# A change to a kernel

A Trainium2 kernel in Tile. Each change is traced through the code before it is run; then its result is given, and at the end why.

## The inputs

From the reference program:

~~~python
D_MODEL = 2048
BATCH = 1
SEQ = 256
DEPTH = 1
DIFF_HEADS = 8
DIFF_D = 64
NSA_HEADS = 8
NSA_KV = 2
NSA_GROUP = NSA_HEADS // NSA_KV
NSA_DK = 128
NSA_DV = 128
CMP_LEN = 32
CMP_STRIDE = 16
CMP_HIDDEN = 256
SLC_LEN = 64
SLC_TOPK = 16
WINDOW = 512
N_BUCKETS = 32
MAX_DISTANCE = 128
D_FF = 5632
CONV_W = 3
Q_BLOCK = 128
EPS = 1e-6
NEG = -1e30
FORCE = 1e30
TINY = 1e-30
DIFF_QK = DIFF_HEADS * 2 * DIFF_D
DIFF_V = DIFF_HEADS * 2 * DIFF_D
NSA_Q = NSA_HEADS * NSA_DK
NSA_K = NSA_KV * NSA_DK
NSA_V = NSA_KV * NSA_DV
N_GATES = NSA_HEADS * 3
SPLIT_SIZES = (DIFF_QK, DIFF_QK, DIFF_V, NSA_Q, NSA_K, NSA_V, NSA_K, NSA_V, NSA_K, NSA_V, N_GATES)
IN_COLS = 2 * DIFF_QK + DIFF_V + NSA_Q + 3 * (NSA_K + NSA_V) + N_GATES
MIX_WIDTH = DIFF_HEADS * 2 * DIFF_D + NSA_HEADS * NSA_DV
ATTN_WIDTH = D_MODEL // 2
HEAD_DIM = 64
N_Q_HEADS = ATTN_WIDTH // HEAD_DIM
N_KV_HEADS = 2
GROUP = N_Q_HEADS // N_KV_HEADS
KV_WIDTH = N_KV_HEADS * HEAD_DIM
WINDOW_2 = 128
BLOCK = 128
def setup_inputs(seed=0):
    out = dict(first_inputs(seed))
    for name, value in second_inputs(seed + 1).items():
        if name != "x":
            out[name + "_2"] = value
    return out
def setup_inputs(seed=0):
    import zlib
    import numpy as np
    out = dict(_drawn_inputs(seed))
    spreads = {}
    factors = {'lambda_q2': 8.0,
     'cmp_pos_k': 8.0,
     'conv_b': 5.884,
     'rnn_lb_logits_2': 8.0,
     'rnn_norm_gain_2': 3.908}
    for name, (base, spread) in spreads.items():
        noise = np.random.default_rng([zlib.crc32(name.encode()), seed]).standard_normal(out[name].shape)
        drawn = base * np.exp(spread * noise) if base else spread * noise
        out[name] = __import__('jax').numpy.asarray(drawn.astype(out[name].dtype))
    for name, factor in factors.items():
        out[name] = (out[name] * factor).astype(out[name].dtype)
    return out
~~~

## The kernel

This version passes the check below. Parts that the changes do not touch are left out, as marked.

~~~python
import math
from collections import deque
from contextlib import ExitStack
import numpy as np
import concourse.bass as bass
import concourse.tile as tile
from concourse import mybir
from concourse._compat import with_exitstack
from concourse.masks import make_identity
F32 = mybir.dt.float32
F32R = mybir.dt.float32r
U8 = mybir.dt.uint8
AF = mybir.ActivationFunctionType
ALU = mybir.AluOpType
AX = mybir.AxisListType
PSUM = bass.MemoryType.PSUM
P = 128
S = 256
D = 2048
KT = D // P
D_FF = 5632
D_FF2 = 8192
NEG = -1e30
# ... lines 24 to 29 stand in the diff
    ("pre_mix", 16), ("pre_ffn", 16), ("mix_pre2", 16), ("mlp_pre2", 16), ("subln", 1),
    ("conv_w", 3 * 88), ("conv_b", 88), ("attn_gain", 8), ("lb", 16), ("rnn_gain", 1),
    ("pos_k", 32), ("pos_v", 32),
):
# ... lines 34 to 37 left out
LEVELS = (64, 32, 16, 8, 4, 2, 1)
@with_exitstack
def tile_two_blocks(ctx, tc, x, xt, w_in, w_out, w_up, w_down, w1k, w2k, w1v, w2v, w_in2, w_out2, w_up2, w_down2,
                    cvec, lamv, tline, post1, post2, post3, post4, sinks, cmask, dist, hmask, vmask, out, dbg=None):
    nc = tc.nc
    V, A, G, T = nc.vector, nc.scalar, nc.gpsimd, nc.tensor
    def dump(name, ap):
        if dbg is not None and name in dbg:
            nc.gpsimd.dma_start(dbg[name], ap)
    con = ctx.enter_context(tc.tile_pool(name="con", bufs=1))
    big = ctx.enter_context(tc.tile_pool(name="big", bufs=1))
    wp = ctx.enter_context(tc.tile_pool(name="wp", bufs=3))
    sm = ctx.enter_context(tc.tile_pool(name="sm", bufs=4))
    acc = ctx.enter_context(tc.tile_pool(name="acc", bufs=4, space=PSUM))
    att = ctx.enter_context(tc.tile_pool(name="att", bufs=4, space=PSUM))
# ... lines 53 to 64 stand in the diff
    def psum_acc():
# ... lines 66 to 71 stand in the diff
        side.extend(steps)
        credit[1] = len(side) / over
    def pump():
        credit[0] = min(credit[0] + credit[1], 4.0)
        while side and credit[0] >= 1.0:
            credit[0] -= 1.0
            side.popleft()()
    def flush():
        while side:
            side.popleft()()
    def skewed(items):
        n = max(len(i) for i in items)
        out = []
        for i in range(len(items) + n - 1):
            for st in range(n):
                j = i - st
                if 0 <= j < len(items) and st < len(items[j]):
# ... lines 89 to 95 stand in the diff
        i0 = 0
        while i0 < len(ks):
            n = 1
            while n < gmax and i0 + n < len(ks) and ks[i0 + n] == ks[i0] + n:
                n += 1
            raw = wp.tile([P, 4 * WMAX], F32, name="raw", tag="raw")
# ... lines 102 to 116 stand in the diff
                    ahead.popleft()()
                kp = {"wh": (wp, "wh"), "wl": (wp, "wl")} if keep is None else {"wh": keep, "wl": keep}
                h, l = [kp[n_][0].tile([P, 2 * WMAX], F32R, name=n_, tag=kp[n_][1]) for n_ in ("wh", "wl")]
                r = raw[:, i * nco:(i + m) * nco]
                A.copy(h[:, :m * nco], r)
                V.tensor_tensor(l[:, :m * nco], r, h[:, :m * nco].bitcast(F32), op=ALU.subtract)
                for j in range(m):
                    yield i0 + i + j, h[:, j * nco:(j + 1) * nco], l[:, j * nco:(j + 1) * nco]
                    if main:
                        pump()
            i0 += n
    def mm_b(ps, xh, xl, kt, h, l, ntile, first, last):
        for j in range(ntile):
# ... lines 130 to 132 left out
            e = last and (j % 2 == 1 or j == ntile - 1)
            T.matmul(o, hj, xh[:, kt, :], start=f, stop=False, skip_group_check=True)
            T.matmul(o, hj, xl[:, kt, :], start=False, stop=False, skip_group_check=True)
            T.matmul(o, lj, xh[:, kt, :], start=False, stop=e, skip_group_check=True)
    def mm_a(ps, ht, lt, h, l, first, last):
        T.matmul(ps, ht, h, start=first, stop=False)
        T.matmul(ps, lt, h, start=False, stop=False)
# ... lines 140 to 152 stand in the diff
        for i, h, l in stream(w, [r[0] for r in rows], c0, nco):
            for t in range(2):
                mm_a(ps[t], rows[i][1][:, tok(t)], rows[i][2][:, tok(t)], h, l, i == 0, i == n - 1)
        for t in range(2):
            evac(t, ps[t])
    def blocks_apart(w, rows, cuts, evac, keep):
        n = len(rows)
        kept = {}
        for t in range(2):
            for c0, nco in cuts:
                ps = (psum_acc if t == 0 else psum_att)()[:, :nco]
                if t == 0:
                    parts = kept[c0] = []
                    for i, h, l in stream(w, [r[0] for r in rows], c0, nco, keep=keep):
                        parts.append((h, l))
                        mm_a(ps, rows[i][1][:, tok(t)], rows[i][2][:, tok(t)], h, l, i == 0, i == n - 1)
                else:
                    for i, (h, l) in enumerate(kept[c0]):
                        mm_a(ps, rows[i][1][:, tok(t)], rows[i][2][:, tok(t)], h, l, i == 0, i == n - 1)
                evac(t, ps, c0, nco)
    def rstd_into(r, ss, n):
        V.tensor_scalar(r, ss, 1.0 / n, EPS, op0=ALU.mult, op1=ALU.add)
        G.tensor_tensor(r, r, nhalf[:, :r.shape[1]], op=ALU.pow)
    def rstd_of(ss, n, width):
# ... lines 177 to 186 stand in the diff
        ss = sm.tile([P, 8], F32, name="ss", tag="ss")
        r = sm.tile([P, 2], F32, name="rc", tag="rc", bufs=2)
        rb = big.tile([P, S], F32, name="rb", tag="rb")
        def chunk(c):
            def f():
                if post is None:
                    for kt in (c * 2, c * 2 + 1):
                        split_evac(xh[:, kt, :], xl[:, kt, :], first[kt // 4][:, kt % 4, :], col(gain, kt))
                else:
                    ys, ry = post
                    for t in range(2):
                        xc = xs[:, t, c * S:(c + 1) * S]
                        V.scalar_tensor_tensor(xc, ys[c // 2][:, t, (c % 2) * S:(c % 2 + 1) * S], ry[t], xc,
                                               op0=ALU.mult, op1=ALU.add)
                    ps = psum_att()
                    for t in range(2):
                        for i in range(2):
                            kt = c * 2 + i
                            T.transpose(ps[:, i * S + t * P:i * S + (t + 1) * P], xs[:, t, kt * P:(kt + 1) * P], ident)
                    for i in range(2):
                        kt = c * 2 + i
# ... lines 208 to 216 stand in the diff
            for t in range(2):
                A.activation(junk[:, :512], xs[:, t, c * 512:(c + 1) * 512], AF.Square, accum_out=ss[:, t * 4 + c:t * 4 + c + 1])
        def rms():
            s2 = sm.tile([P, 2], F32, name="s2", tag="s2")
            V.tensor_reduce(s2, ss.rearrange("p (t c) -> p t c", t=2), axis=AX.X, op=ALU.add)
            rstd_into(r, s2, D)
            ps = psum_att()
            for t in range(2):
                d = sm.tile([P, P], F32, name="rd", tag="rd", bufs=2)
                V.tensor_scalar(d, ones[:, :P], r[:, t:t + 1], None, op0=ALU.mult)
# ... lines 227 to 232 stand in the diff
    def bc(ap, n):
        return ap.unsqueeze(1).to_broadcast([P, n, S])
    def half(ps):
        return ps.rearrange("p (a s) -> p a s", a=2)
    class OutProj:
        def __init__(self, pool, w, gpost):
            self.pool, self.w, self.ys = pool, w, None
            self.grow = []
            for i in range(2):
                g = pool.tile([P, 1024], F32, name="grow", tag="b4")
                nc.gpsimd.dma_start(g, gpost[:, i * 1024:(i + 1) * 1024].to_broadcast([P, 1024]))
                self.grow.append(g)
        def part(self, rows, last=False, apart=2):
            first = self.ys is None
            if first:
                self.ys = [self.pool.tile([P, 2, 512], F32, name="y", tag="b4") for _ in range(4)]
            ys, grow = self.ys, self.grow
            if not last:
                for c in range(4):
                    def evac(t, ps, c=c):
                        if first:
                            A.copy(ys[c][:, t, :], ps)
                        else:
                            V.tensor_tensor(ys[c][:, t, :], ps, ys[c][:, t, :], op=ALU.add)
                    block_a(self.w, rows, c * 512, 512, evac)
                return None
            ss = [sm.tile([P, 8], F32, name="ssy", tag=f"ssy{t}", bufs=2) for t in range(2)]
            r = []
            done = [0, 0]
            cuts = [(0, 512), (512, 512), (1024, 512), (1536, 256), (1792, 256)]
            late = cuts[-apart:]
            def evac(t, ps, c0, n):
                y = ys[c0 // 512][:, t, c0 % 512:c0 % 512 + n]
                V.tensor_tensor(y, ps, y, op=ALU.add)
                i = done[t]
                done[t] += 1
                A.activation(junk[:, :n], y, AF.Square, accum_out=ss[t][:, i:i + 1])
                if i == len(cuts) - 1:
                    s1 = sm.tile([P, 1], F32, name="s1", tag="s1")
                    V.tensor_reduce(s1, ss[t][:, :len(cuts)], axis=AX.X, op=ALU.add)
                    r.append(rstd_of(s1, D, 1)[:, 0:1])
                V.tensor_tensor(y, y, grow[c0 // 1024][:, c0 % 1024:c0 % 1024 + n], op=ALU.mult)
            for c0, n in cuts[:-apart]:
                block_a(self.w, rows, c0, n, lambda t, ps: evac(t, ps, c0, n))
            blocks_apart(self.w, rows, late, evac, (self.pool, "b4"))
            return ys, r
    def rows_of(k0, n, h, l, j0=0):
        return [(k0 + i, h[:, j0 + i, :], l[:, j0 + i, :]) for i in range(n)]
    with ExitStack() as c1:
        pb = c1.enter_context(tc.tile_pool(name="pb1", bufs=10))
        pm = c1.enter_context(tc.tile_pool(name="pm1", bufs=1))
        pw = c1.enter_context(tc.tile_pool(name="pw1", bufs=3))
        def b4(name):
            return pb.tile([P, 4, S], F32, name=name, tag="b4")
        xf = [b4("xf") for _ in range(4)]
        def load_xt(k, n):
            for g in range(k // 4, (k + n + 3) // 4):
# ... lines 290 to 328 stand in the diff
            T.matmul(ps[:, P:384], q[:, P:S], k, start=True, stop=True)
        def softmax_parts(ps, nT, mn, s, e, i0):
            for t, (o, n, b0) in enumerate(TILES):
                V.tensor_tensor_reduce(e[:, o:o + n], ps[:, o:o + n], nT[:, b0:b0 + n], 1.0, 3.0e38,
                                       ALU.add, ALU.min, mn[:, i0 + t:i0 + t + 1])
            for t, (o, n, _) in enumerate(TILES):
                A.activation(e[:, o:o + n], e[:, o:o + n], AF.Exp, bias=mn[:, i0 + t:i0 + t + 1], scale=-1.0,
                             accum_out=s[:, i0 + t:i0 + t + 1])
        def transposed(e, name):
            pt = psum_att()
            for j in range(3):
                T.transpose(pt[:, j * P:(j + 1) * P], e[:, j * P:(j + 1) * P], ident)
            eT = pw.tile([P, 384], F32, name=name, tag="eT", bufs=4)
            A.copy(eT, pt[:, :384])
            return eT
        def evac_q(dst, scale_b):
# ... lines 345 to 361 stand in the diff
                st["s"] = sm.tile([P, 4], F32, name="s", tag="s")
                st["e"] = []
                ps2 = [psum_att() for _ in range(2)]
                rows = [slice(64 * m, 64 * m + 64) for m in range(2)]
                for m in range(2):
                    T.matmul(ps2[m][:, 0:P], q[rows[m], j, 0:P], k[rows[m], j, 0:P], start=True, stop=True)
                for m in range(2):
                    T.matmul(ps2[m][:, P:384], q[rows[m], j, P:S], k[rows[m], j, :], start=True, stop=True)
                for m in range(2):
                    e = pw.tile([P, 384], F32, name="e", tag=f"e{m}", bufs=2)
                    softmax_parts(ps2[m], tt[:, j, :], st["mn"], st["s"], e, 2 * m)
                    st["e"].append(e)
            def s1():
# ... lines 375 to 399 left out
            def s3():
                pt = psum_att()
                for t in range(2):
                    T.transpose(pt[:, tok(t)], st["on"][:, tok(t)], ident)
                split_evac(dh, dl, pt[:, :S], sg8)
            return [s0, s1, s2, s3]
        kcT = pm.tile([P, 32], F32, name="kcT")
        vcb = pm.tile([P, 8, P], F32, name="vcb")
        def compress(i, kv, w1, w2, pos):
            bt = pb.tile([P, 32, 2, 16], F32, name="bt", tag="b4")
            G.memset(bt[:, :, :, 15:16], 0.0)
            for g in range(2):
                src = kv[:, 2 * i + g, :]
                win = bass.AP(tensor=src.tensor, offset=src.offset, ap=[list(src.ap[0]), [1, 32], [16, 15]])
                po_ = cv[:, _CV[pos]:_CV[pos] + 32].unsqueeze(2).to_broadcast([P, 32, 15])
                V.tensor_tensor(bt[:, :, g, 0:15], win, po_, op=ALU.add)
            bh = pb.tile([P, 32, 32], F32R, name="bh", tag="b4")
            bl = pb.tile([P, 32, 32], F32R, name="bl", tag="b4")
            btv = bt.rearrange("p l g c -> p l (g c)")
# ... lines 419 to 434 stand in the diff
            def s0():
                pt = psum_att()
                for j in range(2):
# ... lines 438 to 440 left out
            def s1():
                hT = st["hT"]
                po = psum_att()
                if i == 0:
                    for j in range(2):
                        T.matmul(po[:, :32], w2s[:, j, :], hT[:, j, :], start=j == 0, stop=j == 1)
                    V.tensor_copy(kcT, po[:, :32])
                else:
                    hr = pm.tile([P, 2, 2, 4, 16], F32, name="hr")
                    for j in range(2):
                        V.tensor_copy(hr[:, j], hT[:, j, :].rearrange("p (g c) -> p g c", g=2).unsqueeze(2)
                                      .to_broadcast([P, 2, 4, 16]))
                    hrv = hr.rearrange("p j g h c -> p j (g h c)")
                    for g in range(2):
                        for j in range(2):
# ... lines 456 to 462 stand in the diff
            ps = [psum_acc() for _ in range(3)]
            for i, h, l in stream(w_in, range(KT), c0, nco):
                mm_b(ps[:1], xh, xl, i, h, l, 2, i == 0, i == KT - 1)
                for t in range(2):
                    mm_a(ps[1 + t][:, :nco - 256], xh[:, i, tok(t)], xl[:, i, tok(t)], h[:, 256:], l[:, 256:],
                         i == 0, i == KT - 1)
            V.tensor_tensor(t_[:, 0:2, :], half(ps[0]), bc(rb, 2), op=ALU.mult)
            for t in range(2):
                A.mul(t_[:, 2 + t, :], ps[1 + t][:, :256], rc[:, t:t + 1])
                if nco > 512:
                    A.activation(gt[:, t, :], ps[1 + t][:, 256:280], AF.Sigmoid, scale=rc[:, t:t + 1])
            return t_
        pcT = pm.tile([P, 2, S], F32, name="pcT")
        def cmp_scores(nq, g):
            st = {}
            def s0():
                pc = st["pc"] = pm.tile([P, 2, 4, 16], F32, name="pc", tag="pc", bufs=2)
                ps = psum_att()
# ... lines 481 to 493 left out
            def s1():
# ... lines 495 to 510 left out
        def nsa_head(h, nq, tt, branches):
            g, j = h // 4, h % 4
            st = {"e": [], "pT": []}
            def s0():
                for bi, (kvt, _) in enumerate(branches):
# ... lines 516 to 521 left out
                    st["e"].append((e, s))
            def s1():
                for (e, s), (_, b) in zip(st["e"], branches):
# ... lines 525 to 528 left out
                    for t, (o, n, _) in enumerate(TILES):
                        V.tensor_scalar(e[:, o:o + n], e[:, o:o + n], rs[:, t:t + 1], None, op0=ALU.mult)
                    st["pT"].append(transposed(e, "pT"))
            def s2():
                po = psum_att()
                T.matmul(po[:, :S], vcb[:64, h, :], pcT[:64, g, :], start=True, stop=False)
                for i, (pT, (kvt, _)) in enumerate(zip(st["pT"], branches)):
                    v = kvt[:, 2:4, g * P:(g + 1) * P]
                    T.matmul(po[:, :S], v[:, 0, :], pT[:, 0:S], start=False, stop=False)
                    T.matmul(po[:, P:S], v[:, 1, :], pT[:, S:384], start=False, stop=i == 1)
                A.copy(mh[:, 4 + h, :], po[:, :S])
# ... lines 540 to 550 stand in the diff
            nq = b4("nq")
            block_b(w_in, 3072 + g * 512, 512, xh, xl, evac_q(nq, rbn))
            if g == 0:
                flush()
            tt = load_T(8 + 4 * g)
# ... lines 556 to 565 stand in the diff
        dump("m2", m2[:, :8].bitcast(F32))
        xh, xl, rc, rb = to_xT("pre_ffn", op.part(rows_of(4, 4, m2, m2[:, 4:]), True))
    dump("x1", xs)
    def feed_forward(pool, pa, op, groups, up, parts):
        act = {}
        def down(gs, last):
            rows = []
            for g in gs:
                rows += rows_of(4 * g, 4, *act.pop(g))
            return op.part(rows, last)
        todo = list(parts)
        for g in range(groups):
            y = up(g)
            ah = pa.tile([P, 4, S], F32R, name="ah", tag="ah")
            al = pa.tile([P, 4, S], F32R, name="al", tag="al")
            A.copy(ah, y)
            V.tensor_tensor(al, y, ah.bitcast(F32), op=ALU.subtract)
            act[g] = (ah, al)
            if len(todo) > 1 and g == todo[0][-1] + 1:
                down(todo.pop(0), False)
        return down(todo[0], True)
    with ExitStack() as c2:
        pf = c2.enter_context(tc.tile_pool(name="pf1", bufs=11))
        pa = c2.enter_context(tc.tile_pool(name="pa1", bufs=5))
        op = OutProj(pf, w_down, post2)
        def up(g):
            ab = []
            for u in range(2):
                y = pf.tile([P, 4, S], F32, name="cy", tag="b4")
                def evac(b, ps):
                    z = pf.tile([P, 2, S], F32, name="z", tag="z", bufs=3)
                    V.tensor_tensor(z, half(ps), bc(rb, 2), op=ALU.mult)
                    for i in range(2):
                        j = 2 * b + i
                        ch = u * 44 + g * 4 + j
                        w = [col("conv_w", q_ * 88 + ch) for q_ in range(3)]
                        A.activation(y[:, j, :], z[:, i, :], AF.Identity, bias=col("conv_b", ch), scale=w[2])
                        for q_ in (1, 0):
                            d = 2 - q_
                            V.scalar_tensor_tensor(y[:, j, d:], z[:, i, :S - d], w[q_], y[:, j, d:],
                                                   op0=ALU.mult, op1=ALU.add)
# ... lines 607 to 613 left out
        xh, xl, rc, rb = to_xT("mix_pre2", res)
    dump("x2", xs)
    with ExitStack() as c3:
        pb = c3.enter_context(tc.tile_pool(name="pb2", bufs=11))
        pm = c3.enter_context(tc.tile_pool(name="pm2", bufs=1))
        pw = c3.enter_context(tc.tile_pool(name="pw2", bufs=2))
        def b4(name):
            return pb.tile([P, 4, S], F32, name=name, tag="b4")
        mh = pm.tile([P, 12, S], F32R, name="mh")
        ml = pm.tile([P, 12, S], F32R, name="ml")
# ... lines 624 to 648 left out
            def f(b, ps):
                V.tensor_tensor(dst[:, 2 * b:2 * b + 2, :], half(ps), bc(sb, 2), op=ALU.mult)
            return f
        def recur(hf, fl, qr):
# ... lines 653 to 670 left out
                def f():
                    E = st[L] = b4("E")
                    bv, ev = runs(bb, L), runs(E, L)
                    ref = bv[:, :, L - 1:L].to_broadcast([P, 4 * S // (2 * L), L])
                    G.tensor_tensor(ev[:, :, L:], bv[:, :, L:], ref, op=ALU.subtract)
                    G.tensor_tensor(ev[:, :, :L], ref, bv[:, :, :L], op=ALU.subtract)
                    A.activation(E, E, AF.Exp)
                    V.tensor_tensor(ev[:, :, L:], ev[:, :, L:], runs(qr, L)[:, :, L:], op=ALU.mult)
                    V.tensor_tensor(ev[:, :, :L], ev[:, :, :L], runs(ky, L)[:, :, :L], op=ALU.mult)
                return f
            def products(L):
                def f():
                    E = st.pop(L)
                    ps = psum_att()
                    if L == P:
                        for j in range(4):
                            T.matmul(ps[:, j * P:(j + 1) * P], E[:, j, 0:P], E[:, j, P:S], start=True, stop=True)
                        A.copy(at[:, 2], ps.rearrange("p (h s) -> p h s", h=4))
                        return
                    for b in range(2):
                        for j in range(4):
                            eb = E[:, j, b * P:(b + 1) * P]
                            up = eb.rearrange("p (n l) -> p n l", l=2 * L)[:, :, L:]
                            T.matmul(ps[:, (b * 4 + j) * 64:(b * 4 + j + 1) * 64], eb, up, start=True, stop=True)
                    dst = at[:, 0:2].rearrange("p b h s -> p (b h) s")
                    src = ps.rearrange("p (m t) -> p m t", m=8)
                    if L == 64:
                        A.copy(dst[:64, :, 64:], src[:64])
                    else:
                        li = LEVELS.index(L) - 1
                        V.copy_predicated(dst.rearrange("p m (n l) -> p m n l", l=2 * L)[:, :, :, L:],
                                          hm[:, li, :].unsqueeze(1).to_broadcast([P, 8, 64])
                                          .rearrange("p m (n l) -> p m n l", l=L),
                                          src.rearrange("p m (n l) -> p m n l", l=L))
                return f
            def diagonal(b):
                def f():
                    ps = psum_att()
                    for j in range(4):
                        T.matmul(ps[:, tok(j)], ky[:, j, tok(b)], qr[:, j, tok(b)], start=True, stop=True)
                    V.copy_predicated(at[:, b], dg.unsqueeze(1).to_broadcast([P, 4, P]), ps.rearrange("p (h s) -> p h s", h=4))
                return f
            lv = (128,) + LEVELS
            steps = [gates, sums, decays(lv[0]), diagonal(0), diagonal(1)]
# ... lines 715 to 720 left out
        def window_heads(hg, qa, kd, va):
# ... lines 722 to 727 left out
            def head(i):
                h = hg * 4 + i
                d = {}
                def s0():
# ... lines 732 to 734 left out
                    rows = slice(64 * (h % 2), 64 * (h % 2) + 64)
# ... lines 736 to 746 left out
                def s1():
# ... lines 748 to 763 left out
            def end():
                mn, s = st["mn"], st["s"]
                es = sm.tile([P, 8], F32, name="es", tag="es")
                V.tensor_tensor(es.rearrange("p (i t) -> p i t", t=2), mn.rearrange("p (i t) -> p i t", t=2),
                                nsk[:, hg * 4:hg * 4 + 4].unsqueeze(2).to_broadcast([P, 4, 2]), op=ALU.subtract)
                A.activation(es, es, AF.Exp)
                V.tensor_tensor(s, s, es, op=ALU.add)
                V.reciprocal(s, s)
                sv = s.rearrange("p (i t) -> p i t", t=2)
                for t in range(2):
                    V.tensor_tensor(ao[t][:, hg * 256:(hg + 1) * 256].rearrange("p (i d) -> p i d", i=4),
                                    st["ex"].rearrange("p i (t d) -> p i t d", t=2)[:, :, t, :],
                                    sv[:, :, t:t + 1].to_broadcast([P, 4, 64]), op=ALU.mult)
            return [head(i) for i in range(4)]
        def window_out():
            def norm():
                so = sm.tile([P, 2], F32, name="so", tag="so")
                sq = sm.tile([P, 2, 2], F32, name="sq", tag="sq")
# ... lines 782 to 789 left out
                def f():
                    pt = psum_att()
                    for t in range(2):
                        T.transpose(pt[:, tok(t)], ao[t][:, j * P:(j + 1) * P], ident)
                    split_evac(mh[:, j, :], ml[:, j, :], pt[:, :S], col("attn_gain", j))
                return f
            return [norm] + [tr(j) for j in range(8)]
        def recur_out(j, at, iv, gv, dh, dl):
            st = {}
            def s0():
# ... lines 800 to 812 left out
            def s1():
# ... lines 814 to 855 left out
        ats[1], steps = recur(1, *fq)
        side_add(steps, 46)
        qa = q_block(1)
        iv = [natural(3328, AF.Copy)]
        side_add(skewed(window_heads(2, qa, kd, va) + window_heads(3, qa, kd, va)) + window_out(), 46)
        iv.append(natural(3328 + 512, AF.Copy))
        gv = [natural(4352, AF.Silu)]
        side_add(skewed([recur_out(j, ats[0], iv[0], gv[0], mh[:, 8 + j, :], ml[:, 8 + j, :]) for j in range(4)]), 16)
        gv.append(natural(4352 + 512, AF.Silu))
        flush()
        m2 = big.tile([P, KT, S], F32R, name="m2", tag="xh")
        op = OutProj(pb, w_out2, post3)
        side_add(skewed([recur_out(j, ats[1], iv[1], gv[1], m2[:, j, :], m2[:, 4 + j, :]) for j in range(4)]), 40)
        op.part(rows_of(0, 12, mh, ml))
        flush()
        dump("mh2", mh.bitcast(F32))
        dump("m22", m2[:, :8].bitcast(F32))
        xh, xl, rc, rb = to_xT("mlp_pre2", op.part(rows_of(12, 4, m2, m2[:, 4:]), True))
    dump("x3", xs)
    with ExitStack() as c4:
        pf = c4.enter_context(tc.tile_pool(name="pf2", bufs=11))
        pa = c4.enter_context(tc.tile_pool(name="pa2", bufs=5))
        op = OutProj(pf, w_down2, post4)
        def up(g):
            y = pf.tile([P, 4, S], F32, name="uy", tag="b4")
            def evac(b, ps):
                V.scalar_tensor_tensor(y[:, 2 * b:2 * b + 2, :], half(ps), 0.0, bc(rb, 2), op0=ALU.max, op1=ALU.mult)
            block_b(w_up2, g * 512, 512, xh, xl, evac)
            A.activation(y, y, AF.Square)
            return y
        ys, r = feed_forward(pf, pa, op, 16, up, ((0, 1, 2, 3), (4, 5, 6, 7), (8, 9, 10, 11), (12, 13, 14), (15,)))
        for t in range(2):
            for c in range(4):
                xc = xs[:, t, c * 512:(c + 1) * 512]
                V.scalar_tensor_tensor(xc, ys[c][:, t, :], r[t], xc, op0=ALU.mult, op1=ALU.add)
                nc.sync.dma_start(out[tok(t), c * 512:(c + 1) * 512], xc)
def _bucket(delta):
    n = np.maximum(delta, 0)
    nf = np.maximum(n, 1).astype(np.float32)
    large = 16 + (np.log(nf / np.float32(16)) / np.float32(math.log(8.0)) * np.float32(16)).astype(np.int32)
    return np.where(n < 16, n, np.minimum(large, 31))
def _lay_out(inp):
# ... lines 898 to 900 left out
    def add(a):
        cols.append(np.ascontiguousarray(a, dtype=f))
    def tiles(v):
        return v.reshape(-1, P).T
    add(tiles(g["pre_mix_norm"][0]))
    add(tiles(g["pre_ffn_norm"][0]))
    add(tiles(g["mix_pre_gain_2"][0]))
    add(tiles(g["mlp_pre_gain_2"][0]))
    add(tiles(g["diff_subln"][0]))
    for j in range(3):
        add(tiles(g["conv_w"][0, j]))
# ... lines 912 to 918 left out
    cvec = np.concatenate(cols, axis=1)
    lamv = np.stack([g["lambda_q1"][0], g["lambda_q2"][0], g["lambda_k1"][0], g["lambda_k2"][0]]).reshape(1, 256)
    delta = 128 + np.arange(P)[:, None] - np.arange(S)[None]
    tline = np.concatenate([g["rel_bias"], np.full((1, 16), NEG, f)], axis=0)[np.where(delta >= 0, _bucket(delta), 32)].transpose(2, 0, 1)
    q = np.arange(S)
    c = np.arange(16)
    cm = ((16 * c[None] + 31 <= q[:, None]) & (c[None] < 15)).astype(f)
    cmask = cm.reshape(2, P, 16).transpose(1, 0, 2)
# ... lines 927 to 931 left out
    vmask = (np.arange(P)[:, None] // 16 == np.arange(8)[None]).astype(f)
# ... lines 933 to 940 left out
def kernel(**inputs):
# ... lines 942 to 947 left out
    for i, a in enumerate(_lay_out(inputs)):
        arrays[f"in_{i}_dram"] = a
        args.append(nc.dram_tensor(f"in_{i}_dram", a.shape, _mybir.dt.from_np(a.dtype), kind="ExternalInput").ap())
    args.append(nc.dram_tensor("out_0_dram", (S, D), F32, kind="ExternalOutput").ap())
# ... lines 952 to 955 left out
~~~

## The check

Each version is built for the chip and then run in the instruction-level simulator with its race detector on. The run must end, and the outputs must be finite and agree with the reference within bounds. A version can fail by a data race, a semaphore race, a deadlock, NaN or inf, wrong values, a read of memory that it has not written, or a refusal by the build. The simulator fills memory that was never written with NaN and refuses most reads of bytes that still belong to an earlier tile. Tile gives a tile its slot at its first write; tiles of one tag take their slots in the order in which the code first writes them, while other ready work may be reordered; a deadlock over slots is found when the kernel is built.

## Change 1, to the kernel above

~~~diff
--- before.py
+++ after.py
@@ -24,6 +24,8 @@
 TINY = 1e-30
 EPS = 1e-6
 WMAX = 512
+WARM = 8
+NR = 4
 _CV = {}
 _n = 0
 for _name, _w in (
@@ -53,12 +55,13 @@
     cv = con.tile([P, NCV], F32, name="cv")
     xs = big.tile([P, 2, D], F32, name="xs")
     nc.sync.dma_start(cv[:, :KT], cvec[:, :KT])
+    ones = con.tile([P, S], F32, name="ones")
+    V.memset(ones, 1.0)
     ident = con.tile([P, P], F32, name="ident")
     make_identity(nc, ident)
     nhalf = con.tile([P, 16], F32, name="nhalf")
     G.memset(nhalf, -0.5)
-    ones = con.tile([P, S], F32, name="ones")
-    G.memset(ones, 1.0)
+    junk = con.tile([P, 512], F32, name="junk")
     def col(name, i=0):
         o = _CV[name] + i
         return cv[:, o:o + 1]
@@ -66,6 +69,10 @@
         return acc.tile([P, 512], F32, name="pacc", tag="acc")
     def psum_att():
         return att.tile([P, 512], F32, name="patt", tag="att")
+    A.copy(junk[:, :S], ones)
+    warm = psum_att()
+    for _ in range(WARM):
+        T.matmul(warm[:, :S], ones[:, :P], ones, start=True, stop=True)
     side = deque()
     credit = [0.0, 0.0]
     def side_add(steps, over):
@@ -89,7 +96,7 @@
                     out.append(items[j][st])
         return out
     ahead = deque()
-    early = deque()
+    loads = deque()
     def stream(w, ks, c0, nco, main=True, keep=None):
         gmax = min(8, 4 * WMAX // nco)
         pmax = min(4, 2 * WMAX // nco)
@@ -102,15 +109,12 @@
             rv = raw[:, :n * nco].rearrange("p (k c) -> p k c", k=n)
             r0 = ks[i0] * P
             src = w[r0:r0 + n * P, c0:c0 + nco].rearrange("(k p) c -> p k c", p=P)
-            if len(early) == 5:
-                nc.sync.dma_start(rv[:, :2], src[:, :2])
-                early.popleft()()
-                nc.sync.dma_start(rv[:, 2:], src[:, 2:])
-                early.popleft()()
-            else:
-                nc.sync.dma_start(rv, src)
-            if early:
-                early.popleft()()
+            cut = loads.popleft() if loads else [n]
+            for a in cut:
+                if callable(a):
+                    a()
+                else:
+                    nc.sync.dma_start(rv[:, a[0]:a[1]] if a != n else rv, src[:, a[0]:a[1]] if a != n else src)
             for i in range(0, n, pmax):
                 m = min(pmax, n - i)
                 if main and ahead:
@@ -140,13 +144,19 @@
         T.matmul(ps, ht, l, start=False, stop=last)
     def tok(t):
         return slice(t * P, (t + 1) * P)
-    def block_b(w, c0, nco, xh, xl, evac):
+    def block_b(w, c0, nco, xh, xl, evac, before=None):
         nt = nco // P
         ps = [psum_acc() for _ in range((nt + 1) // 2)]
         for i, h, l in stream(w, range(KT), c0, nco):
             mm_b(ps, xh, xl, i, h, l, nt, i == 0, i == KT - 1)
-        for b, p in enumerate(ps):
-            evac(b, p)
+        def end():
+            for b, p in enumerate(ps):
+                evac(b, p)
+        if before == "wait":
+            return end
+        if before:
+            before()
+        end()
     def block_a(w, rows, c0, nco, evac):
         ps = [psum_acc()[:, :nco] for _ in range(2)]
         n = len(rows)
@@ -177,10 +187,17 @@
         r = sm.tile([P, 16], F32, name="rstd", tag="rstd")
         rstd_into(r[:, :width], ss, n)
         return r
-    junk = con.tile([P, 512], F32, name="junk")
     def split_evac(dh, dl, ps, g):
         A.mul(dh, ps, g)
         V.scalar_tensor_tensor(dl, ps, g, dh.bitcast(F32), op0=ALU.mult, op1=ALU.subtract)
+    def load_x(c):
+        cs = slice(c * 512, (c + 1) * 512)
+        nc.sync.dma_start(xs[:, :, cs], x[:, cs].rearrange("(t p) c -> p t c", p=P))
+    def both(*steps):
+        def f():
+            for step in steps:
+                step()
+        return f
     def to_xT(gain, post=None, first=None):
         xh = big.tile([P, KT, S], F32R, name="xh", tag="xh")
         xl = big.tile([P, KT, S], F32R, name="xl", tag="xl")
@@ -208,9 +225,8 @@
                         split_evac(xh[:, kt, :], xl[:, kt, :], ps[:, i * S:(i + 1) * S], col(gain, kt))
                 if c % 2 == 1 and c > 1 and post is not None:
                     squares(c // 2 - 1)
-                if c == 7:
-                    for c_ in range(4) if post is None else (3,):
-                        squares(c_)
+                if c == 7 and post is not None:
+                    squares(3)
                     rms()
             return f
         def squares(c):
@@ -227,6 +243,10 @@
                 T.transpose(ps[:, t * P:(t + 1) * P], d, ident)
             A.copy(rb, ps[:, :S])
         ahead.extend([chunk(c) for c in range(8)])
+        if post is None:
+            ld = [lambda c=c: load_x(c) for c in range(4)]
+            sq = [lambda c=c: squares(c) for c in range(4)]
+            ahead.extend([both(), ld[0], ld[1], ld[2], both(ld[3], sq[0]), sq[1], sq[2], both(sq[3], rms)])
         for _ in range(1 if post is None else 2):
             ahead.popleft()()
         return xh, xl, r, rb
@@ -290,39 +310,44 @@
                 a, b = max(k, 4 * g), min(k + n, 4 * g + 4)
                 nc.sync.dma_start(xf[g][:, a - 4 * g:b - 4 * g, :], xt[a * P:b * P, :].rearrange("(k p) s -> p k s", p=P))
         load_xt(0, 2)
-        early.extend([lambda: load_xt(2, 2), lambda: nc.sync.dma_start(cv[:, KT:], cvec[:, KT:]),
-                      lambda: load_xt(4, 4), lambda: load_xt(8, 8),
-                      lambda: nc.sync.dma_start(xs, x.rearrange("(t p) c -> p t c", p=P))])
+        loads.extend([
+            [(0, 1), (1, 2), lambda: load_xt(2, 2), (2, 4)],
+            [lambda: load_xt(4, 4), (0, 4)],
+            [lambda: load_xt(8, 4), (0, 4), lambda: load_xt(12, 4)],
+        ])
         xh, xl, rc, rb = to_xT("pre_mix", first=xf)
         mh = pm.tile([P, 12, S], F32R, name="mh")
         ml = pm.tile([P, 12, S], F32R, name="ml")
         cm = pm.tile([P, 2, 16], F32, name="cm")
-        nc.gpsimd.dma_start(cm, cmask)
         cmn = pm.tile([P, 2, 16], F32, name="cmn")
-        V.tensor_scalar(cmn, cm, -NEG, NEG, op0=ALU.mult, op1=ALU.add)
         vm = pm.tile([P, 8], F32, name="vm")
-        nc.gpsimd.dma_start(vm, vmask)
         rbd = pm.tile([P, S], F32, name="rbd")
         rbn = pm.tile([P, S], F32, name="rbn")
+        def consts():
+            nc.sync.dma_start(cv[:, KT:], cvec[:, KT:])
+            nc.sync.dma_start(cm, cmask)
+            nc.sync.dma_start(vm, vmask)
+            nc.sync.dma_start(lv, lamv.to_broadcast([P, 256]).rearrange("p (a b) -> p a b", a=4))
         def scales():
             V.tensor_scalar(rbd, rb, -0.125, None, op0=ALU.mult)
             V.tensor_scalar(rbn, rb, -(128 ** -0.5), None, op0=ALU.mult)
+        def others():
             V.tensor_scalar(sg8, col("subln"), 0.8, None, op0=ALU.mult)
-        ahead.append(scales)
+            V.tensor_scalar(cmn, cm, -NEG, NEG, op0=ALU.mult, op1=ALU.add)
+            V.tensor_tensor(lp, lv[:, 0:2, :], lv[:, 2:4, :], op=ALU.mult)
+            V.tensor_reduce(ls, lp, axis=AX.X, op=ALU.add)
+            A.activation(ls, ls, AF.Exp)
+            V.scalar_tensor_tensor(nlam, ls[:, 1:2], -0.2, ls[:, 0:1], op0=ALU.add, op1=ALU.subtract)
+        ahead.extend([both(scales, consts), others])
         def load_T(h0):
             t_ = pm.tile([P, 4, S], F32, name="tt", tag="tt", bufs=2)
-            nc.gpsimd.dma_start(t_, tline[h0:h0 + 4].rearrange("h p s -> p h s"))
-            V.tensor_scalar(t_, t_, -1.0, None, op0=ALU.mult)
+            nc.sync.dma_start(t_, tline[h0:h0 + 4].rearrange("h p s -> p h s"))
+            G.tensor_scalar(t_, t_, -1.0, 1.0, op0=ALU.mult, op1=ALU.mult)
             return t_
         lv = pm.tile([P, 4, 64], F32, name="lv")
-        nc.gpsimd.dma_start(lv, lamv.to_broadcast([P, 256]).rearrange("p (a b) -> p a b", a=4))
         lp = pm.tile([P, 2, 64], F32, name="lp")
-        V.tensor_tensor(lp, lv[:, 0:2, :], lv[:, 2:4, :], op=ALU.mult)
         ls = pm.tile([P, 2], F32, name="ls")
-        V.tensor_reduce(ls, lp, axis=AX.X, op=ALU.add)
-        A.activation(ls, ls, AF.Exp)
         nlam = pm.tile([P, 1], F32, name="nlam")
-        V.scalar_tensor_tensor(nlam, ls[:, 1:2], -0.2, ls[:, 0:1], op0=ALU.add, op1=ALU.subtract)
         sg8 = pm.tile([P, 1], F32, name="sg8")
         def scores(ps, q, k):
             T.matmul(ps[:, 0:P], q[:, 0:P], k[:, 0:P], start=True, stop=True)
@@ -345,17 +370,18 @@
             def f(b, ps):
                 V.tensor_tensor(dst[:, 2 * b:2 * b + 2, :], half(ps), bc(scale_b, 2), op=ALU.mult)
             return f
-        def diff_block(i):
+        def diff_block(i, before=None):
             q, k = b4("dq"), b4("dk")
-            block_b(w_in, i * 512, 512, xh, xl, evac_q(q, rbd))
+            block_b(w_in, i * 512, 512, xh, xl, evac_q(q, rbd), before)
+            tt = load_T(4 * i)
             block_b(w_in, 1024 + i * 512, 512, xh, xl, evac_q(k, rb))
             v = pb.tile([P, 2, 512], F32, name="dv", tag="b4")
             def evac(t, ps):
                 A.mul(v[:, t, :], ps, rc[:, t:t + 1])
             block_a(w_in, rows_of(0, KT, xh, xl), 2048 + i * 512, 512, evac)
-            return q, k, v
-        def diff_head(j, qkv, tt, dh, dl):
-            q, k, v = qkv
+            return q, k, v, tt
+        def diff_head(j, qkv, dh, dl):
+            q, k, v, tt = qkv
             st = {}
             def s0():
                 st["mn"] = sm.tile([P, 4], F32, name="mn", tag="mn")
@@ -419,16 +445,17 @@
             A.copy(bh, btv)
             V.tensor_tensor(bl, btv, bh.bitcast(F32), op=ALU.subtract)
             w2s = pm.tile([P, 2, P], F32, name="w2s", tag="w2s", bufs=2)
-            nc.gpsimd.dma_start(w2s, w2.rearrange("(k p) c -> p k c", p=P))
+            nc.sync.dma_start(w2s, w2.rearrange("(k p) c -> p k c", p=P))
             st = {}
-            def rows8(c):
+            def rows(c):
                 def f():
                     if c == 0:
                         st["hid"] = psum_att()[:32, :256]
-                    for i_, h, l in stream(w1, range(8 * c, 8 * c + 8), 0, 256, False):
-                        l_ = 8 * c + i_
+                        st["w"] = stream(w1, range(32), 0, 256, False)
+                    for _ in range(NR):
+                        l_, h, l = next(st["w"])
                         mm_a(st["hid"], bh[:, l_, :], bl[:, l_, :], h, l, l_ == 0, l_ == 31)
-                    if c == 3:
+                    if c == 32 // NR - 1:
                         hs = st["hs"] = pm.tile([32, 256], F32, name="hs", tag="hs")
                         A.activation(hs, st["hid"], AF.Gelu_apprx_tanh)
                 return f
@@ -456,7 +483,7 @@
                             T.matmul(po[:64, tok(g)], hrv[:, j, g * 64:(g + 1) * 64], w2s[:, j, :], start=j == 0, stop=j == 1)
                     for h in range(8):
                         A.mul(vcb[:64, h, :], po[:64, tok(h // 4)], vm[:64, h % 4:h % 4 + 1])
-            return [rows8(c) for c in range(4)] + [s0, s1]
+            return [rows(c) for c in range(32 // NR)] + [s0, s1]
         gt = pm.tile([P, 2, 24], F32, name="gt")
         def kv_block(c0, nco):
             t_ = b4("kv")
@@ -540,11 +567,12 @@
                 V.tensor_tensor(ml[:, 4 + h, :], po[:, :S], mh[:, 4 + h, :].bitcast(F32), op=ALU.subtract)
             return [s0, s1, s2]
         kv = b4("kcvc")
-        block_b(w_in, 4096, 512, xh, xl, evac_q(kv, rb))
-        side_add(compress(0, kv, w1k, w2k, "pos_k") + compress(1, kv, w1v, w2v, "pos_v"), 76)
-        tt = load_T(0)
-        qkv = diff_block(0)
-        side_add(skewed([diff_head(j, qkv, tt, mh[:, j, :], ml[:, j, :]) for j in range(4)]), 44)
+        kv_evac = block_b(w_in, 4096, 512, xh, xl, evac_q(kv, rb), "wait")
+        def kv_done():
+            kv_evac()
+            side_add(compress(0, kv, w1k, w2k, "pos_k") + compress(1, kv, w1v, w2v, "pos_v"), 60)
+        qkv = diff_block(0, kv_done)
+        side_add(skewed([diff_head(j, qkv, mh[:, j, :], ml[:, j, :]) for j in range(4)]), 44)
         kw = kv_block(5120, 536)
         ks = kv_block(4608, 512)
         for g in range(2):
@@ -556,10 +584,9 @@
             side_add(cmp_scores(nq, g) + skewed([nsa_head(4 * g + j, nq, tt, ((kw, 2), (ks, 1))) for j in range(4)]), 60 if g == 0 else 46)
         qkv = diff_block(1)
         flush()
-        tt = load_T(4)
         m2 = big.tile([P, KT, S], F32R, name="m2", tag="xh")
         op = OutProj(pb, w_out, post1)
-        side_add(skewed([diff_head(j, qkv, tt, m2[:, j, :], m2[:, 4 + j, :]) for j in range(4)]), 44)
+        side_add(skewed([diff_head(j, qkv, m2[:, j, :], m2[:, 4 + j, :]) for j in range(4)]), 44)
         op.part(rows_of(0, 4, mh, ml) + rows_of(8, 8, mh, ml, 4))
         flush()
         dump("mh", mh.bitcast(F32))
~~~

### Trace

1. The hunks in order.
- `WARM = 8`, `NR = 4`: constants.
- `ones` is set by `V.memset`; `junk` is declared earlier.
- `A.copy(junk[:, :S], ones)`; eight matmuls into `warm` (tag `att`).
- `early` becomes `loads`; `stream` issues the `raw` DMA in cuts.
- `block_b` gains `before`, which can defer `evac` (tag `acc`).
- `load_x`, `both`; `squares` and `rms` of the first `to_xT` go into `ahead`.
- `consts` and `others` become `ahead` steps beside `scales`; `load_T` uses the sync queue and `G.tensor_scalar`.
- `diff_block` calls `load_T` itself (tag `tt`, bufs 2).
- `w2s` loads on sync; `rows(c)` draws 4 items from one long-lived `stream` (tags `raw`, `wh`, `wl`, bufs 3).
- The `kv` evacuation and `side_add(compress..., 60)` move into `kv_done`.

2. Warm-up. `warm[:, :S]` is 256 fp32 columns, inside one bank. `ones` is written first. Every matmul has `start=True`. Nothing reads `warm`, so its slot frees after the eighth matmul. Closed.

3. `loads`. With `nco` 512, `gmax` 4 and `pmax` 2, a block has 4 groups and 8 pairs, with one `ahead` pop per pair. The cuts cover rows 0-1, 1-2, 2-4, then 0-4, then 0-4. The fourth group gets `cut = [4]`, and `a != n` is false, so the whole DMA goes out. For a tuple, `a != n` is true. Pair p pops chunk p+1, which reads k-tiles 2p+2 and 2p+3. `load_xt(2, 2)` precedes pair 0, `load_xt(4, 4)` precedes pair 2, and `load_xt(8, 4)` and `load_xt(12, 4)` precede pair 4.

4. Checking step 3 with numbers. Pair 0 pops chunk 1 (tiles 2, 3): loaded in group 0. Pair 1 pops chunk 2 (tiles 4, 5). Pair 1 is still in group 0, and `load_xt(4, 4)` sits in group 1's cut. In the passing code, group 0 ran three `early` entries, the third being `load_xt(4, 4)`, all before pair 0, which fits this same pop pattern.

5. Step 4 needs a test of the pop count. The loop reads `for i in range(0, n, pmax):`, `if main and ahead:`, `ahead.popleft()()`. `to_xT` ends with `for _ in range(1 if post is None else 2): ahead.popleft()()`, so chunk 0 runs inside `to_xT`. `pmax = min(4, 2 * WMAX // nco)` = 2 and `gmax = min(8, 2048 // 512)` = 4. Group 0 therefore has `i` = 0 and 2, giving two pops: chunk 1, then chunk 2. The new queue agrees with this count. After chunks 1 to 7, `both()` fills pair 7 of the `kv` block. The eight pairs of the q block take `ld[0]`, `ld[1]`, `ld[2]`, `both(ld[3], sq[0])`, `sq[1]`, `sq[2]`, `both(sq[3], rms)` and `both(scales, consts)`. That puts `rbd` just before the q evacuation. The count stands.

6. Following chunk 2. `for kt in (c * 2, c * 2 + 1)` gives kt 4 and 5, and `split_evac(..., first[kt // 4][:, kt % 4, :], ...)` reads `xf[1][:, 0, :]` and `xf[1][:, 1, :]`. Who has written `xf[1]` at this point of the trace? `load_xt(0, 2)` runs `g` in `range(0, 1)` and writes `xf[0][:, 0:2]`. `load_xt(2, 2)` runs `range(0, 1)` and writes `xf[0][:, 2:4]`. Only `load_xt(4, 4)`, with `range(1, 2)`, writes `xf[1]`, and it runs when `loads.popleft()` is reached for group 1, after group 0's pair loop has ended. So `A.mul(dh, ps, g)` reads `xf[1]` before any write to it.

7. The next boundary. Group 1 pops chunk 3 (tiles 6, 7, written by then) at pair 2, and chunk 4 (tiles 8, 9) at pair 3. `load_xt(8, 4)` is in group 2's cut, so `xf[2][:, 0:2]` is also read before its write. In the passing code `load_xt(8, 8)` ran in group 1, ahead of that pop. Group 2 pops chunks 5 and 6 after both remaining loads, and chunk 7 follows; these are in order.

8. Does any line reorder this? Tile takes dependencies from the order of tracing. The read of `xf[1]` comes first, so the later DMA is ordered behind it as a write after a read, not ahead of it. The diff prints the whole of `stream` from `rv = ...` to `if main and ahead:`, and the listing continues with `ahead.popleft()()`; no line between them runs a load early. The first `main` stream is the `kv` block, `block_b(w_in, 4096, 512, ...)`. The tile has no write and so no slot under the first-write rule when it is read. The printed lines show a read of unwritten SBUF on every schedule. In value terms `xh` and `xl` tiles 4, 5, 8, 9 would be NaN.

9. Deferred evacuation. The `kv` block holds 2 `acc` slots and the q block takes the other 2, 4 of 4. `before()` evacuates `kv` with `rb`, written by `rms` at q pair 6. `end()` uses `rbd`, from pair 7. The k block then gets freed slots. No cycle here.

10. Constants. `consts` writes `cv[:, KT:]`, `cm`, `vm`, `lv` at q pair 7. `compress` reads `cv` in `kv_done`, after it. `others` pops at k pair 0, before the readers of `sg8`, `cmn` and `nlam`. Each `squares(c)` follows its `load_x(c)`. All DMAs moved to sync are fp32 to fp32, so no cast is needed. `G.tensor_scalar` touches SBUF only.

11. The long-lived stream. For `nco` 256 a `raw` group is 8 tiles and a pair step is 4, so one `raw` stays open across two `rows` steps. Credit is 20/60 per pump, so steps are 3 pumps apart and at most one main `raw` is taken in between: 2 or 3 live of 3. Each `h`, `l` pair is consumed within its step. `l_` runs 0 to 31. `hid` holds one `att` slot of 4 while only `s0`, `s1` follow. No slot deadlock shows. The k and v blocks give 32 pumps, about 10 steps; the rest drain in queue order before `cmp_scores`.

12. `tt`: `load_T(4)` in `diff_block(1)` needs the slot of `load_T(8)`, whose readers were queued at g = 0. With 60 as divisor over 64 later pumps (16, then 16 of the q block, before this call only 32), some readers are traced after the write. Such readers would sit in `side` and do not need the new `tt`; a deadlock is not shown. The step counts lie in part in lines left out.

13. Weighing. The read of `xf[1]` at pair 1 of the first block is certain and comes first in the program, with `xf[2]` behind it. The slot wait of step 12 is only possible. The forecast is a failure by a read of memory never written.

Verdict before the run: it reads memory that it has not written, or goes out of bounds (chance of passing: 4 in 100).

### Result

The version read memory that it had not written, or went out of bounds.

~~~text
RuntimeError: Attempt to read data for sbuf tensor xf_106 (id: 13) accessed memory that's uninitialized
~~~

## Trying a fix

Steps 6 and 7 found it. The message names `xf_106`, one of the four `xf` tiles; the number does not say which. Per step 6, pair 1 of group 0 reads `xf[1]` before `load_xt(4, 4)`; per step 7, pair 3 reads `xf[2]` before `load_xt(8, 4)`.

~~~diff
--- before.py
+++ after.py
@@ -312,7 +312,7 @@
         load_xt(0, 2)
         loads.extend([
-            [(0, 1), (1, 2), lambda: load_xt(2, 2), (2, 4)],
-            [lambda: load_xt(4, 4), (0, 4)],
-            [lambda: load_xt(8, 4), (0, 4), lambda: load_xt(12, 4)],
+            [(0, 1), (1, 2), lambda: load_xt(2, 2), (2, 4), lambda: load_xt(4, 4)],
+            [(0, 4), lambda: load_xt(8, 4)],
+            [(0, 4), lambda: load_xt(12, 4)],
         ])
         xh, xl, rc, rb = to_xT("pre_mix", first=xf)
~~~

Group 0 now traces the loads of tiles 2 to 7 before popping chunks 1 and 2, group 1 loads tiles 8 to 11 before chunks 3 and 4, and group 2 loads tiles 12 to 15 before chunks 5 and 6. Chunk 7 follows. The weight cuts still cover rows 0 to 3, and no tile or slot is added. The remaining risk is a hidden second fault, such as a slot cycle over `tt` or `raw`; the printed counts suggest none. Chance of passing: 77 in 100.

The patched version passed the check.

The run confirms that the patched version passes the whole check, with no slot deadlock over `tt` or `raw`; it was not run on a chip. The try said that the printed counts suggest no such fault, but for `tt` the step counts lie in part in lines left out, so it is the run and not the counts that settles this. The patch cures the fault and undoes nothing: the loads and weight cuts keep their written order, and only the pair loops now come later in it. By the code, calling `load_xt(4, 4)` and `load_xt(8, 4)` beside `load_xt(0, 2)` would also mend it (not run). Both moves ran together, so neither is proven alone.

## Why change 1 failed

The rule comes from the code: `stream` runs a group's whole `cut` before that group's pairs, and each pair pops one `ahead` step, so a load in the next cut is traced after every pop of this group. The kernel before the change kept the order through `early`, which ran `load_xt(4, 4)` in group 0 and `load_xt(8, 8)` in group 1.

By the code, a chip would be harmed too (not run): stale SBUF bytes would enter four k-tiles of `xh` and `xl`.

The trace in hindsight. Step 6 decided it, on the pop count of step 5. The second early read, in step 7, follows from the same count, and the patched version removes both; no run showed it alone.

Step 12 is false in "With 60 as divisor over 64 later pumps". That divisor governs 16 pumps, those of the g = 1 `nq` block; the next `side_add` resets `credit[1]` with 46. Its claim that some readers are traced after the write rested on that rate and on step counts that lie in part in lines left out. The failing version was built with those `tt` lines and reached the simulator, and the patched version passed with them, which settles the doubt of a deadlock over slots.

Step 8's remark that the tile has no slot when read follows the first-write rule of the check, and the message neither shows nor denies it; its NaN values were not seen, since the run stopped at the read.

To carry over. When loads and their readers stand in two queues of deferred steps that one loop drains at different rates (one cut per group, one `ahead` step per pair), list for each pop the tiles it reads and check that their load was traced before that pop, whether in the same group's cut or anywhere earlier.
